# Hybrid forward pass: gated linear recurrence, RWKV recurrence and feed-forward blocks

A Trainium2 kernel in Tile, and a series of changes to it. Each change is traced through the code, then its result is given.

The kernel runs one sequence of 512 tokens and width 1024 through a gated linear recurrence, a feed-forward block, an RWKV layer and a second feed-forward block. In the RWKV layer `step(n)` walks 17 steps over chunks of 64 tokens: the tensor engine multiplies into single-bank PSUM tiles of tag `"bank"` with 8 slots, and the scalar and vector engines evacuate them into SBUF tiles such as `W`, `tu` and `svs`. Within a step, `prep_begin`, `prep_s` and `prep_t` build the operands for `n + 1`, while `fill` advances generators on three lanes. Each `tail` generator normalises a pair of chunks and writes the transposed result into `V`, a view of `self.x`. Dependencies tracked on tile bytes, together with the slots of each tag, order the engines.

## The inputs

The reference program's inputs, by name, type and shape:

~~~text
x: float32 [1, 512, 1024]
lru_norm: float32 [1, 1024]
lru_w_in: float32 [1, 1024, 2048]
lru_b_in: float32 [1, 2048]
lru_conv_w: float32 [1, 4, 1024]
lru_conv_b: float32 [1, 1024]
lru_gate_w: float32 [1, 2, 16, 64, 64]
lru_gate_b: float32 [1, 2, 16, 64]
lru_lambda: float32 [1, 1024]
lru_w_out: float32 [1, 1024, 1024]
lru_b_out: float32 [1, 1024]
rwkv_norm: float32 [1, 1024]
rwkv_mix: float32 [1, 6, 1024]
rwkv_w_rkv: float32 [1, 3, 1024, 1024]
rwkv_w0: float32 [1, 1024]
rwkv_w1: float32 [1, 1024, 64]
rwkv_w2: float32 [1, 64, 1024]
rwkv_a0: float32 [1, 1024]
rwkv_a1: float32 [1, 1024, 64]
rwkv_a2: float32 [1, 64, 1024]
rwkv_g1: float32 [1, 1024, 160]
rwkv_g2: float32 [1, 160, 1024]
rwkv_k_k: float32 [1, 1024]
rwkv_k_a: float32 [1, 1024]
rwkv_r_k: float32 [1, 16, 64]
rwkv_ln_w: float32 [1, 1024]
rwkv_ln_b: float32 [1, 1024]
rwkv_w_out: float32 [1, 1024, 1024]
ffn_norm: float32 [2, 1024]
ffn_w_up: float32 [2, 1024, 6144]
ffn_conv_w: float32 [2, 3, 3072]
ffn_conv_b: float32 [2, 3072]
ffn_w_down: float32 [2, 3072, 1024]
final_norm: float32 [1024]
~~~

## The kernel

This version passes the check below. Parts that the changes do not touch are left out, as marked.

~~~python
from contextlib import ExitStack
import concourse.bass as bass
import concourse.tile as tile
from concourse import mybir
from concourse.masks import make_identity
F32 = mybir.dt.float32
F32R = mybir.dt.float32r
AF = mybir.ActivationFunctionType
ALU = mybir.AluOpType
AX = mybir.AxisListType
PSUM = bass.MemoryType.PSUM
DRAM = bass.MemoryType.DRAM
P = 128
D = 1024
T = 512
KB = D // P
DFF = 3072
FB = DFF // P
C = 64
NC = T // C
EPS = 1e-6
GN_EPS = 64e-5
DECAY_C = 0.6065306597126334
N4 = 21
WARM2 = 4
WARM = 14
PARAMS = [
# ... lines 28 to 35 left out
class Kernel:
    def __init__(self, ctx, tc, I, out):
        self.ctx, self.tc, self.nc, self.I, self.out = ctx, tc, tc.nc, I, out
    def mm3(self, ps, w, x, start, stop):
# ... lines 40 to 44 left out
        nc.tensor.matmul(ps, wl, xh, start=False, stop=stop)
    def push(self, task, lane=0):
        self.tasks[lane].append(task)
    def background(self, n, lane=0):
        tasks = self.tasks[lane]
        self.due[lane] += n
        while self.due[lane] >= 1:
            self.due[lane] -= 1
            while tasks and next(tasks[0], None) is None:
                tasks.pop(0)
    def need(self, what):
        while what not in self.done:
            self.background(1)
    def drain(self):
        for lane, tasks in enumerate(self.tasks):
            while tasks:
                self.background(1, lane)
        self.due = [0, 0, 0]
    def bank(self, name="ps"):
        return self.psum.tile([P, 512], F32, tag="bank", name=name, bufs=8)
    def b4(self, dt, shape, name):
        return self.xsp.tile([P] + list(shape), dt, tag="b4", name=name, bufs=N4)
    def pair(self, name):
        t = self.b4(F32R, (2, T), name)
        return t[:, 0], t[:, 1]
    def split(self, src, hi, lo, dve=False):
        (self.nc.vector.tensor_copy if dve else self.nc.scalar.copy)(hi, src)
        self.nc.vector.tensor_tensor(lo, src, hi.bitcast(F32), ALU.subtract)
    def plan_weights(self):
        I = self.I
        plan = []
        def add(w, r0, c0, k=2):
            plan.append((w[r0 : r0 + k * P, c0 : c0 + D // k].rearrange("(k p) c -> p k c", p=P), k))
        def full(w, groups, rows=8):
            for g in groups:
                for k in range(0, rows, 2):
                    add(w, k * P, g * 512)
        def ffn(l):
            up, dn = I["ffn_w_up"][l], I["ffn_w_down"][l]
            def gu(third):
                for sub in range(2):
                    for half in range(2):
                        for k in range(0, 8, 2):
                            add(up, k * P, half * DFF + third * 1024 + sub * 512)
            def dd(third):
                for g in range(2):
                    for k in range(0, 8, 2):
                        add(dn, third * 1024 + k * P, g * 512)
# ... lines 93 to 162 left out
    def setup(self):
        self.tasks, self.due, self.done = ([], [], []), [0, 0, 0], set()
        nc, tc, ctx = self.nc, self.tc, self.ctx
        self.const = ctx.enter_context(tc.tile_pool(name="const", bufs=1))
        self.psum = ctx.enter_context(tc.tile_pool(name="psum", bufs=1, space=PSUM))
        self.xsp = ctx.enter_context(tc.tile_pool(name="xsp", bufs=1))
        dram = ctx.enter_context(tc.tile_pool(name="dram", bufs=1, space=DRAM))
        self.xd = dram.tile([P, KB, T], F32, name="xd")
        self.tgd = dram.tile([160, T], F32, name="tgd")
        c = self.const
        self.x = c.tile([P, KB, T], F32, name="x")
        self.ident = c.tile([P, P], F32, name="ident")
        make_identity(nc, self.ident)
        self.inv_d = c.tile([P, 1], F32, name="inv_d")
        nc.vector.memset(self.inv_d, 1.0 / D)
        self.mhalf = c.tile([P, 1], F32, name="mhalf")
        nc.scalar.mul(self.mhalf, self.inv_d, -0.5 * D)
        self.pv = c.tile([P, 4 * P], F32, name="pv")
# ... lines 181 to 186 left out
    def load_params(self):
        nc, I = self.nc, self.I
        raw = self.xsp.tile([P, 4, P], F32, tag="sq", name="pvraw", bufs=3)
# ... lines 190 to 202 left out
    def params_group(self, g):
        ps = self.bank("pvps")
        self.nc.tensor.transpose(ps[:, :P], self.pvraw[:, g, :], self.ident)
        self.nc.vector.tensor_copy(self.pv[:, g * P : (g + 1) * P], ps[:, :P])
    def params_rest(self):
# ... lines 208 to 211 left out
        self.om = self.const.tile([P, 48], F32, name="om")
        self.oka = self.const.tile([P, 8], F32, name="oka")
        self.nkk = self.const.tile([P, 8], F32, name="nkk")
# ... lines 215 to 218 left out
    def vec(self, name, i, n=1):
        c = self.col[name] + i
        return self.pv[:, c : c + n]
    def norm_begin(self):
        self.sqacc = self.xsp.tile([P, T], F32, tag="sq", name="sqacc", bufs=3)
    def norm_block(self, cb, gain, room=None):
# ... lines 225 to 231 left out
        else:
            sq = self.xsp.tile([P, T], F32, tag="sq", name="sq", bufs=3)
# ... lines 234 to 236 left out
    def norm_end(self, rbs):
# ... lines 238 to 241 left out
        ms = self.xsp.tile([P, 4], F32, tag="ms", name="ms", bufs=2)
        nc.vector.tensor_scalar(ms, ps[:, :4], EPS, None, ALU.add)
        yield from self.inverse_root(ms, rbs)
    def inverse_root(self, ms, rbs):
        nc = self.nc
        rs = self.xsp.tile([P, 4], F32, tag="rs", name="rs", bufs=2)
# ... lines 248 to 252 left out
        rb = self.xsp.tile([P, T], F32, tag="sq", name="rb", bufs=3)
# ... lines 254 to 256 left out
    def load_x(self):
# ... lines 258 to 260 left out
        ln = self.const.tile([P, 8], F32, name="ln")
        lnr = self.xsp.tile([P, T], F32, tag="sq", name="lnr", bufs=3)[0:8, 0:P]
# ... lines 263 to 274 left out
        def warm(n):
            for i in range(n):
                nc.tensor.transpose(ps[:, i % 4 * P : i % 4 * P + P], self.ident, self.ident)
# ... lines 278 to 281 left out
        self.ssq = self.const.tile([P, 4, 4], F32, name="ssq4")
# ... lines 283 to 292 left out
        def squares(i):
            for b in range(4):
                sq = self.xsp.tile([P, 256], F32, tag="sq", name="sqin", bufs=3)
                self.tc.keep_in_program_order(nc.scalar.activation(sq, xin[i][:, b, :], AF.Square, accum_out=self.ssq[:, b, i : i + 1]))
        return xs, block, squares, warm
    def lru(self):
        nc, tc, I = self.nc, self.tc, self.I
        xs, block, squares, warm = self.load_x()
        with tc.tile_pool(name="lru", bufs=1) as pool:
            def t(tag, bufs, dt=F32, n=T):
                return pool.tile([P, n], dt, tag=tag, name=tag, bufs=bufs)
# ... lines 304 to 307 left out
            def blocks():
                for cb in range(2, KB):
                    block(cb)
                    yield 1
            gh = pool.tile([P, 2, 8, P], F32R, name="gh")
            gl = pool.tile([P, 2, 8, P], F32R, name="gl")
            nsp, sp, hsp, cb2, nb = (pool.tile([P, 8], F32, name=n) for n in ("nsp8", "sp8", "hsp8", "cb2", "nb"))
            graws = []
            def gate_weights():
                lam = self.vec("lru_lambda", 0, 8)
                y, s, s2 = (pool.tile([P, 8], F32, name=n) for n in ("spy", "sps", "sps2"))
                nc.scalar.activation(y, lam, AF.Abs)
                nc.scalar.activation(y, y, AF.Exp, scale=-1.0)
                nc.vector.tensor_scalar(s, y, 2.0, None, ALU.add)
                nc.vector.reciprocal(s, s)
                nc.vector.tensor_tensor(s, s, y, ALU.mult)
                nc.vector.tensor_tensor(s2, s, s, ALU.mult)
                nc.vector.memset(sp, 1.0 / 17)
                yield 1
                for j in range(7, -1, -1):
                    nc.vector.tensor_tensor(sp, sp, s2, ALU.mult)
                    nc.vector.tensor_scalar(sp, sp, 1.0 / (2 * j + 1), None, ALU.add)
                yield 1
                nc.vector.tensor_tensor(sp, sp, s, ALU.mult)
                nc.vector.tensor_scalar(sp, sp, 16.0, None, ALU.mult)
                nc.vector.tensor_scalar(s, lam, -8.0, 0.0, ALU.mult, ALU.max)
                nc.vector.tensor_tensor(sp, sp, s, ALU.add)
                nc.vector.tensor_scalar(nsp, sp, -1.0, None, ALU.mult)
                nc.vector.tensor_scalar(hsp, sp, 0.5, None, ALU.mult)
                bu = self.vec("lru_b_in", 8, 8)
                nc.vector.tensor_tensor(cb2, self.vec("lru_conv_w", 0, 8), self.vec("lru_conv_w", 8, 8), ALU.add)
                for j in range(2, 4):
                    nc.vector.tensor_tensor(cb2, cb2, self.vec("lru_conv_w", 8 * j, 8), ALU.add)
                nc.vector.tensor_tensor(cb2, cb2, bu, ALU.mult)
                nc.vector.tensor_tensor(cb2, cb2, self.vec("lru_conv_b", 0, 8), ALU.add)
                nc.vector.tensor_scalar(nb, bu, -1.0, None, ALU.mult)
                yield 1
                yield from self.params_rest()
                for g in range(2):
                    graws.append(self.b4(F32, (8, P), "graw"))
                    nc.gpsimd.memset(graws[g], 0.0)
                    for e in range(2):
                        src = I["lru_gate_w"][0, g].rearrange("(b e) c d -> e c b d", e=2)[e]
                        nc.sync.dma_start(graws[g][e * 64 : (e + 1) * 64, :, e * 64 : (e + 1) * 64], src)
                    yield 1
                for g in range(2):
                    self.split(graws[g], gh[:, g], gl[:, g])
                    yield 1
            st, us, rbs, root = {}, {}, [], []
            def first(c):
                if c < 2:
                    squares(2 * c)
                    squares(2 * c + 1)
                    if c == 1:
                        self.params_group(0)
                        self.push(gate_weights())
                        ms = self.xsp.tile([P, 4], F32, tag="ms", name="ms", bufs=2)
# ... lines 365 to 370 left out
            def take(b, ps):
                u = us[b] = t("u", 4, n=T + 3)
                nc.vector.tensor_copy(u[:, 0:3], nb[:, b : b + 1].to_broadcast([P, 3]))
                nc.vector.tensor_tensor(u[:, 3:], ps, rbs[0], ALU.mult)
# ... lines 375 to 411 left out
            def branch(b, ps):
                yn[b] = t("yn", 4)
                nc.vector.tensor_tensor(yn[b], ps, rbs[0], ALU.mult)
            def gated(bs):
# ... lines 416 to 418 left out
                for b in bs:
# ... lines 420 to 423 left out
                    else:
                        ox = pool.tile([P, 2, T], F32R, tag="out", name="out", bufs=4)
# ... lines 426 to 440 left out
            def fin(b, ps):
                xb = self.x[:, b, :]
                nc.vector.scalar_tensor_tensor(xb, ps, self.vec("lru_b_out", b), xb, ALU.add, ALU.add)
                xs2[b] = self.norm_block(b, self.vec("ffn_norm", b))
# ... lines 445 to 447 left out
    def ffn(self, l, xs, finish, after=None):
        nc, tc = self.nc, self.tc
        last = l == 1
        with tc.tile_pool(name=f"ffn{l}", bufs=1) as pool:
            def t(tag, bufs, dt=F32, n=T):
                return pool.tile([P, n], dt, tag=tag, name=tag, bufs=bufs)
            rbs, norm = [], []
            gpads = [pool.tile([P, T + 2], F32, name=f"gpad{i}") for i in range(2)]
# ... lines 456 to 458 left out
            if last:
                xtok = pool.tile([P, 4, D], F32, name="xtok")
# ... lines 461 to 476 left out
            def gate_up(third):
                hid = []
                for sub in range(2):
# ... lines 480 to 491 left out
                    def up(o, ps):
# ... lines 493 to 497 left out
                        else:
                            hx = pool.tile([P, 2, T], F32R, tag="hid", name="hid", bufs=12)
# ... lines 500 to 553 left out
        def rows(name):
            return I[name][0].rearrange("(k p) c -> p k c", p=P)
        def scaled(t, raw, vec, i, n):
            v = vec[:, i * 8 : i * 8 + 8].unsqueeze(2).to_broadcast([P, KB, n])
            nc.vector.tensor_tensor(t, raw, v, ALU.mult)
# ... lines 559 to 590 left out
    def rwkv(self):
        nc, tc = self.nc, self.tc
        x = self.x
        with tc.tile_pool(name="rbig", bufs=1) as big:
            PC = big.tile([P, KB, NC], F32, name="PC")
            selk = big.tile([P, KB, 8], F32, name="selk")
            early = [big.tile([P, 2, 2, T], F32R, tag=f"LT{i}", name=f"early{i}", bufs=1) for i in range(2)]
            again = lambda name, *shape, dt=F32: big.tile([P] + list(shape), dt, tag=name, name=name, bufs=1)
            self.LT, self.big = lambda i: again(f"LT{i}", 32, C), big
            with tc.tile_pool(name="rl", bufs=1) as pool:
                AR, BK = ([again(f"{part}{i}", 4, 4, 4 * C) for i in range(2)] for part in ("AR", "BK"))
                mk, mr = self.rwkv_lora_k(pool, AR, BK, early)
            LTs = {}
            with tc.tile_pool(name="rk", bufs=1) as pool:
                mv = self.rwkv_krv(pool, mk, mr, AR, BK, PC, selk, LTs)
            with tc.tile_pool(name="rch", bufs=1) as pool:
                return self.rwkv_chunks(pool, mv, AR, BK, PC, selk, LTs, again)
    def mix(self, i, cb, at=None, late=False, dve=(False, False)):
        nc, h = self.nc, self.x
        mt = self.xsp.tile([P, T], F32, tag="sq", name="mt", bufs=3)
# ... lines 611 to 621 left out
    def mixes(self, i, out):
        for cb in range(len(out), KB):
            out.append(self.mix(i, cb, late=True, dve=(False, True) if i == 0 else (True, False)))
            yield 1
    @staticmethod
    def inner(t, b):
        return t[b // 4][:, b % 4, :, C : 3 * C].rearrange("p c (q t) -> p c q t", t=C)
    @staticmethod
    def outer(t, b):
        return t[b // 4][:, b % 4].rearrange("p c (q t) -> p c q t", t=C)[:, :, 0::3, :]
    @staticmethod
    def bytok(t):
        return t.rearrange("p (c q t) -> p c q t", q=2, t=C)
    def rwkv_lora(self, xs):
        nc = self.nc
        self.drain()
        L = self.lora
# ... lines 639 to 650 left out
        def mixes(n):
            for cb in range(len(self.mk), n):
                nc.vector.scalar_tensor_tensor(self.x[:, cb, :], self.x[:, cb, :], self.vec("rwkv_norm", cb), rbs[0], ALU.mult, ALU.mult)
                self.mk.append(self.mix(1, cb))
# ... lines 655 to 661 left out
    def rwkv_lora_k(self, pool, AR, BK, early):
        nc, I = self.nc, self.I
        (ps, rb), mk = self.first, self.mk
        def shifted(cur, old, name):
            f = pool.tile([P, T], F32, tag="lf", name=name, bufs=2)
            g = pool.tile([P, T + 1], F32, tag="lo", name=name, bufs=1)
# ... lines 668 to 672 left out
        tw, ta = pool.tile([P, T], F32R, name="tw"), pool.tile([P, T], F32R, name="ta")
# ... lines 674 to 681 left out
        def gate():
# ... lines 683 to 686 left out
            f2 = pool.tile([P, T], F32, tag="lf", name="lf2", bufs=2)[0:64]
            f3 = pool.tile([P, T + 1], F32, tag="lo", name="lf3", bufs=1)[0:32]
# ... lines 689 to 695 left out
        def second():
            keep = pool.tile([P, 2, C], F32, name="keep")
# ... lines 698 to 712 left out
            for b in range(KB):
# ... lines 714 to 717 left out
                sg = pool.tile([P, T], F32, tag="sg", name="sg", bufs=2)
                nc.scalar.activation(sg, ps, AF.Sigmoid, bias=self.vec("rwkv_w0", b))
                yield 1
                for c in range(4):
                    nc.vector.tensor_tensor_scan(AR[b // 4][:, b % 4, c, C : 3 * C], kp, sg[:, c * P : (c + 1) * P], 0.0, ALU.mult, ALU.add)
                ps = self.bank("l2a")
                nc.tensor.matmul(ps, ws[1][0][:, s], ta, start=True, stop=False)
                nc.tensor.matmul(ps, ws[1][1][64:128, s], ta[64:128, :], start=False, stop=True)
                nc.scalar.activation(self.inner(BK, b), self.bytok(ps), AF.Sigmoid, bias=self.vec("rwkv_a0", b))
                yield 1
        self.push(second())
        mr = []
        def rest():
            for cb in range(4):
                v = early[cb // 2]
                mr.append(self.mix(0, cb, (v[:, cb % 2, 0], v[:, cb % 2, 1]), dve=(False, True)))
                yield 1
        self.push(rest())
        self.push(gate())
        self.project(mk, lambda o, ps: nc.scalar.copy(self.outer(BK, o), self.bytok(ps)), rate=1.9)
        self.drain()
        return mk, mr
    def rwkv_krv(self, pool, mk, mr, AR, BK, PC, selk, LTs):
        nc = self.nc
        def t(tag, bufs):
            return pool.tile([P, T], F32, tag=tag, name=tag, bufs=bufs)
        sel = pool.tile([P, 4, 40], F32, name="sel")
        n8 = pool.tile([P, 4, 40], F32, name="n8")
        for m in (sel, selk, n8):
            nc.gpsimd.memset(m, 0.0)
        for e in range(2):
            hb = slice(e * 64, e * 64 + 64)
            for b in range(4):
                for part in (0, 32):
                    c = part + 2 * b + e
                    nc.gpsimd.memset(sel[hb, b, c : c + 1], 1.0)
            for b in range(KB):
                c = 2 * (b % 4) + e
                nc.gpsimd.tensor_copy(selk[hb, b, c : c + 1], self.vec("rwkv_r_k", b)[hb])
        psb = self.bank("back")
        for j in range(4):
            nc.tensor.transpose(psb[0:40, j * P : (j + 1) * P], sel[:, j, :], self.ident)
        back = self.b4(F32R, (4 * P,), "back")[0:40]
        nc.scalar.copy(back, psb[0:40, :])
        ppads = [pool.tile([P, NC, C + 1], F32, name=f"ppad{i}") for i in range(2)]
        for pp in ppads:
            nc.vector.memset(pp[:, :, 0:1], 1.0)
        bytok = self.bytok
        def prepare(g):
            ssq = self.bank("ssq")
            for j in range(4):
                b = g * 4 + j
                pad = ppads[b % 2]
                pp = pad.rearrange("p (c q) t -> p c q t", q=2)
                Lc, rr, a, ko = self.inner(AR, b), self.outer(AR, b), self.inner(BK, b), self.outer(BK, b)
                sq, pinv, fac, kp = t("tmp", 2), t("pinv", 2), t("fac", 1), t("kp", 1)
                nc.scalar.activation(bytok(pinv), Lc, AF.Exp, scale=DECAY_C)
                nc.scalar.activation(bytok(sq), ko, AF.Square, scale=self.vec("rwkv_k_k", b))
                nc.scalar.activation(bytok(fac), a, AF.Identity, bias=self.oka[:, b : b + 1], scale=self.vec("rwkv_k_a", b))
                nc.scalar.activation(pp[:, :, :, 1:], Lc, AF.Exp, scale=-DECAY_C)
                yield 1
                nc.tensor.matmul(ssq[0:8, :], sel[:, j, 0:8], sq, start=j == 0, stop=j == 3)
                nc.vector.tensor_tensor(bytok(kp), ko, bytok(pinv), ALU.mult)
                nc.vector.scalar_tensor_tensor(a, a, self.vec("rwkv_k_k", b), bytok(kp), ALU.mult, ALU.mult)
                yield 1
                (nc.vector.tensor_copy if g else nc.scalar.copy)(rr, pp[:, :, :, 1:])
                self.done.add(("r", b))
                nc.vector.tensor_tensor(Lc, ko, pp[:, :, :, 0:C], ALU.mult)
                nc.vector.tensor_tensor(ko, bytok(kp), bytok(fac), ALU.mult)
                nc.scalar.copy(PC[:, b, :], pad[:, :, C])
                yield 1
            ss = t("tmp", 2)[0:8]
            nc.scalar.copy(ss, ssq[0:8])
            yield 1
            pt = self.bank("sst")
            for c in range(4):
                nc.tensor.transpose(pt[:, c * 8 : c * 8 + 8], ss[:, c * P : (c + 1) * P], self.ident[0:8, 0:8])
            pv = pt[:, 0:32].rearrange("p (c h) -> p c h", h=8)
            nc.vector.tensor_scalar(n8[:, :, 0:8], pv, 1e-24, None, ALU.max)
            for part in (32, 0):
                nc.vector.reciprocal(n8[:, :, part : part + 8], n8[:, :, 0:8])
            yield 1
            pr = self.bank("rec")
            for c in range(4):
                nc.tensor.transpose(pr[0:40, c * P : (c + 1) * P], n8[:, c, :], self.ident)
            rec = self.b4(F32R, (T,), "rec")[0:40]
            nc.scalar.copy(rec, pr[0:40])
            nc.vector.tensor_tensor(rec[32:40], pr[32:40], rec[32:40].bitcast(F32), ALU.subtract)
            yield 1
            for j in range(4):
                b = g * 4 + j
                Lc = self.inner(AR, b)
                pb = self.bank("knb")
                nc.tensor.matmul(pb, back[:, j * P : (j + 1) * P], rec, start=True, stop=True)
                nc.vector.scalar_tensor_tensor(Lc, Lc, self.nkk[:, b : b + 1], bytok(pb), ALU.mult, ALU.mult)
                if j == 3:
                    self.done.add(("prepare", g))
                if j % 2:
                    yield 1
        def ev_r(b, ps):
            self.need(("r", b))
            rr = self.outer(AR, b)
            nc.vector.tensor_tensor(rr, bytok(ps), rr, ALU.mult)
        def trail(i, out, first):
            gen = self.mixes(i, out)
            return lambda c: [next(gen, None) for _ in range(first if c == 0 else 2)]
# ... lines 824 to 851 left out
    def solve(self, H, AR, BK, LTs):
# ... lines 853 to 856 left out
        O = self.b4(F32, (32, 32), "O")
        if H:
            v = self.big.tile([P, 2, 32, 32], F32, tag="LT1", name="DA", bufs=1)
# ... lines 860 to 881 left out
        if not H:
            A = self.b4(F32, (32, 32), "A")
        nc.vector.transpose(A, D0.rearrange("p u t -> p t u"))
        tmp = D0.rearrange("p u t -> p (u t)")
        X = self.b4(F32, (32, 32), "X")
# ... lines 887 to 895 left out
        LT = LTs[H] = self.LT(H)
# ... lines 897 to 921 left out
        for g in range(2):
            us = slice(g * 16, g * 16 + 16)
            pvs = [bank("ltp") for _ in range(2)]
            for u in range(16):
                for q in range(2):
                    nc.tensor.matmul(pvs[q][lo[q], u, :], m1[hi[q], g * 16 + u, :], LT[hi[q], g * 16 + u, 32:64], start=True, stop=True,
                                     tile_position=(q * 64 + 32, q * 64))
                if u == 7:
                    yield 1
# ... lines 931 to 933 left out
    def rwkv_chunks(self, pool, mv, AR, BK, PC, selk, LTs, again):
        nc, tc, I = self.nc, self.tc, self.I
        V = self.x.rearrange("p k t -> p (k t)").rearrange("p (c n) -> p c n", c=4)
        half = lambda i: slice(i * 64, i * 64 + 64)
        svs = [pool.tile([P, 4, 2, C], F32, name=f"sv{i}") for i in range(2)]
        rts = pool.tile([P, 4, C], F32, name="rts")
        e1 = pool.tile([P, 2, 2, C], F32, name="e1")
        decay = pool.tile([P, KB, 2, NC], F32, name="decay")
        for h in range(2):
            for e in range(2):
                nc.scalar.copy(decay[half(e), :, h, :], PC[half(h)])
        lnws = []
        four = lambda ps: ps.rearrange("p (i t) -> p i t", t=P)
        masks = pool.tile([P, 3, 2, C], F32, name="masks")
        nc.gpsimd.memset(masks, 1.0)
        for q in range(3):
            for e in range(2):
                for z in range(2):
                    m = masks[half(e), q, z, :]
                    nc.gpsimd.affine_select(m, m, [[1, C]], ALU.is_gt if z != q % 2 else ALU.is_ge, 0.0, base=0, channel_multiplier=-1)
        sets, ytok = {}, {}
        bons = [pool.tile([P, 4, 8], F32, name=f"bon{i}") for i in range(2)]
        def tokens(g):
            n = g * 256
            return self.project_tokens(mv, lambda e, ps: nc.scalar.copy(V[:, 2 * e : 2 * e + 2, n : n + 256], ps))
        def load_lnw(H):
            t = pool.tile([P, 8, C], F32, tag="lnw", name="lnw", bufs=1)
            nc.sync.dma_start(t.rearrange("p b i -> p (b i)"), I["rwkv_ln_w"][0, H * 512 : H * 512 + 512].unsqueeze(0).to_broadcast([P, 512]))
            lnws.append(t)
        def groups(n):
            out = []
            for g in range(2):
                m = n - g
                if 0 <= m < 2 * NC:
                    H, c = m // NC, m % NC
                    out.append((g, slice(2 * g, 2 * g + 2), H, c, c // 2, c % 2))
            return out
        def prep_begin(n):
            W, tu = self.b4(F32, (2, 4, P), "W"), self.b4(F32, (2, 4, P), "tu")
            sets[n] = (W, tu[:, 0], tu[:, 1])
            for g, bs, H, c, c2, q in groups(n):
                if c == 0:
                    nc.gpsimd.memset(svs[n % 2][half(1 - q), bs], 0.0)
        def prep_s(n):
            gs = groups(n)
            W = sets[n][0]
            pss = [four(self.bank("s")) for _ in range(2)]
            for i in range(2):
                for g, bs, H, c, c2, q in gs:
                    ch = slice(q * P, (q + 1) * P)
                    for h in range(2):
                        nc.tensor.matmul(pss[h][:, 2 * g + i, :], BK[H][half(h), 2 * g + i, c2, ch], AR[H][half(h), 2 * g + i, c2, ch],
                                         start=True, stop=True, tile_position=(h * 64, 0))
            q0, g0, k = gs[0][5], gs[0][0], len(gs)
            mask = masks[:, q0 : q0 + k].rearrange("p q z t -> p q (z t)").unsqueeze(2).to_broadcast([P, k, 2, P])
            two = lambda t: t[:, 2 * g0 : 2 * (g0 + k)].rearrange("p (g i) t -> p g i t", i=2)
            for h in range(2):
                nc.vector.tensor_tensor(two(W[:, h]), two(pss[h]), mask, ALU.mult)
        def prep_t(n):
            gs = groups(n)
            W, tok, uv = sets[n]
            pt = four(self.bank("tr"))
            for g, bs, H, c, c2, q in gs:
                for i in range(2 * g, 2 * g + 2):
                    nc.tensor.transpose(pt[:, i, :], BK[H][:, i, c2, q * P : (q + 1) * P], self.ident)
            bs = slice(gs[0][1].start, gs[-1][1].stop)
            nc.scalar.copy(tok[:, bs], pt[:, bs])
            for g, bs, H, c, c2, q in gs:
                bh = half(1 - q)
                for h in range(2):
                    part = lambda z: AR[H][half(h), bs, c2, q * P + z * C : q * P + (z + 1) * C]
                    tc.keep_in_program_order(nc.scalar.copy(W[bh, h, bs, bh], part(1 - q)))
                    if h == q:
                        nc.scalar.copy(rts[bh, bs], part(q))
                n0 = H * 512 + g * 256
                v = V[half(q), c2, n0 : n0 + 256].rearrange("p (i t) -> p i t", t=P)
                nc.scalar.copy(uv[half(q), bs], v)
                nc.vector.tensor_copy(svs[n % 2][half(q), bs].rearrange("p i h t -> p i (h t)"), v)
        def fill(i):
            for lane in range(3):
                self.background(self.fills[lane][i], lane)
        def step(n, between):
            gs = groups(n)
            W, tok, uv = sets.pop(n)
            sv = svs[n % 2]
            more = n < 2 * NC
            heads = [(i, h, G) for i in range(2) for h in range(2) for G in gs]
            by_head = lambda ps: ps[:, 0:256].rearrange("p (i h t) -> p i h t", h=2, t=C)
            flat = lambda t: t.rearrange("p i h t -> p i (h t)")
            pe = by_head(self.bank("pe"))
            for i, h, (g, bs, H, c, c2, q) in heads:
                bh = half(1 - q)
                nc.tensor.matmul(pe[bh, i, h], W[:, h, 2 * g + i, bh], sv[:, 2 * g + i, h], start=True, stop=True, tile_position=(0, 64 - q * 64))
            of = slice(0, P) if len(gs) == 2 else half(1 - gs[0][5])
            nc.scalar.copy(e1[of], pe[of])
            py = by_head(self.bank("py"))
            for i, h, (g, bs, H, c, c2, q) in heads:
                kh, bh, b = half(q), half(1 - q), 2 * g + i
                r = rts[bh, b] if h == q else AR[H][bh, b, c2, q * P + q * C : q * P + q * C + C]
                nc.tensor.matmul(py[kh, i, h], r, sv[bh, b, h], start=i + h == 0, stop=False,
                                 tile_position=(64 - q * 64, q * 64))
            if more:
                prep_begin(n + 1)
                prep_s(n + 1)
            between()
            fill(0)
            pu = by_head(self.bank("pu"))
            for i, h, (g, bs, H, c, c2, q) in heads:
                bh = half(1 - q)
                nc.tensor.matmul(pu[bh, i, h], LTs[H][bh, c2 * 8 + (2 * g + i) * 2 + h, :], e1[bh, i, h], start=True, stop=True,
                                 tile_position=(64 - q * 64, 64 - q * 64))
            for g, bs, H, c, c2, q in gs:
                bh = half(1 - q)
                nc.scalar.copy(uv[bh, bs], flat(pu[bh]))
            if more:
                prep_t(n + 1)
            fill(1)
            if any(c < NC - 1 for g, bs, H, c, c2, q in gs):
                pd = by_head(self.bank("pd"))
                for i, h, (g, bs, H, c, c2, q) in heads:
                    if c < NC - 1:
                        b = 2 * g + i
                        nc.tensor.matmul(pd[half(1 - q), i, h], tok[:, b, half(h)], uv[:, b, half(h)], start=True, stop=True, tile_position=(0, 64 - q * 64))
                for g, bs, H, c, c2, q in gs:
                    if c == NC - 1:
                        continue
                    kh, bh = half(q), half(1 - q)
                    Sn = svs[1 - n % 2][kh, bs]
                    w = decay[:, H * 4 + 2 * g : H * 4 + 2 * g + 2, :, c : c + 1].to_broadcast([P, 2, 2, C])
                    if c:
                        nc.vector.tensor_tensor(Sn, pd[bh], sv[bh, bs], ALU.add)
                        nc.vector.tensor_tensor(Sn, Sn, w[kh], ALU.mult)
                    else:
                        nc.vector.tensor_tensor(Sn, pd[bh], w[bh], ALU.mult)
            for i, h, (g, bs, H, c, c2, q) in heads:
                kh, b = half(q), 2 * g + i
                nc.tensor.matmul(py[kh, i, h], W[:, h, b, kh], uv[:, b, half(h)], start=False, stop=i + h == 2, tile_position=(0, q * 64))
            for g, bs, H, c, c2, q in gs:
                if g == 0 and q == 0:
                    ytok[H, c2] = pool.tile([P, 4, P], F32, tag="ytok", name="ytok", bufs=3)
                nc.scalar.copy(ytok[H, c2][half(q), bs], flat(py[half(q)]))
            fill(2)
        def tail(H, c2):
            y = ytok[H, c2].rearrange("p b (h i) -> p (b h) i", h=2)
            wide = lambda ap: ap.unsqueeze(2).to_broadcast([P, 8, C])
            sm = lambda name: self.xsp.tile([P, 8, C], F32, tag="sq", name=name, bufs=3)
            mu, var = (pool.tile([P, 8], F32, tag=k, name=k, bufs=2) for k in ("mu", "var"))
            self.need(("bonus", H))
            nc.vector.tensor_reduce(mu, y, AX.X, ALU.add)
            nc.vector.scalar_tensor_tensor(y, wide(mu), -1.0 / C, y, ALU.mult, ALU.add)
            sq = sm("ysq")
            nc.scalar.activation(sq, y, AF.Square)
            vv = V[:, c2, H * 512 : H * 512 + 512].rearrange("p (b i) -> p b i", i=C)
            bv = sm("bv")
            nc.gpsimd.tensor_tensor(bv, vv, wide(bons[H][:, c2, :]), ALU.mult)
            nc.vector.tensor_reduce(var, sq, AX.X, ALU.add)
            nc.vector.tensor_scalar(var, var, 1.0 / C, GN_EPS, ALU.mult, ALU.add)
            nc.gpsimd.tensor_tensor(mu, var, self.mhalf.to_broadcast([P, 8]), ALU.pow)
            yield 1
            tc.keep_in_program_order(nc.vector.tensor_tensor(y, y, wide(mu), ALU.mult))
            nc.vector.tensor_tensor(y, y, lnws[H], ALU.mult)
            nc.vector.tensor_tensor(y, y, bv, ALU.add)
            yield 1
            pz = self.bank("pz")
            for i in range(4):
                nc.tensor.transpose(pz[:, i * P : (i + 1) * P], ytok[H, c2][:, i, :], self.ident)
            for i in range(4):
                b = H * 4 + i
                nc.scalar.activation(V[:, c2, b * P : (b + 1) * P], pz[:, i * P : (i + 1) * P], AF.Identity, bias=self.vec("rwkv_ln_b", b))
            yield 1
        y = self.x.rearrange("p k t -> p (k t)").rearrange("p (c b t) -> p b c t", c=4, b=KB)
        xr = AR[0].rearrange("p b c w -> p (b c w)").rearrange("p (k t) -> p k t", t=T)
        ys, yv, g2 = {}, [], []
        def bonus(H):
            pn = self.bank("bon")
            for i in range(4):
                b = H * 4 + i
                pr = self.xsp.tile([P, T], F32, tag="sq", name="pr", bufs=3)
                nc.vector.tensor_tensor(self.bytok(pr), self.outer(AR, b), self.outer(BK, b), ALU.mult)
                yield 1
                nc.tensor.matmul(pn[0:8, :], selk[:, b, :], pr, start=i == 0, stop=i == 3)
            bt = self.xsp.tile([P, T], F32, tag="sq", name="bt", bufs=3)
            nc.scalar.copy(bt[0:8, :], pn[0:8, :])
            yield 1
            pt = self.bank("bont")
            for c in range(4):
                nc.tensor.transpose(pt[:, c * 8 : c * 8 + 8], bt[0:8, c * P : (c + 1) * P], self.ident[0:8, 0:8])
            nc.scalar.copy(bons[H], pt[:, 0:32].rearrange("p (c h) -> p c h", h=8))
            self.done.add(("bonus", H))
            yield 1
        def gate_weights():
            tg, tg2, w, w2 = (self.b4(F32, (n,), "g2raw") for n in (T, T, D, D))
            nc.sync.dma_start(tg, self.tgd[0:P, :])
            nc.sync.dma_start(w, I["rwkv_g2"][0, 0:P])
            for e in range(3):
                r = slice(e * 32, e * 32 + 32)
                nc.sync.dma_start(tg2[r], self.tgd[P:160, :])
                nc.sync.dma_start(w2[r], I["rwkv_g2"][0, P:160])
            for _ in range(6):
                yield 1
            tgs = self.pair("tgs")
            self.split(tg, *tgs)
            yield 1
            ts, ws = self.b4(F32R, (T,), "tgs2")[0:96], self.b4(F32R, (D,), "g2s")[0:96]
            for t, raw, r in ((ts, tg2, slice(32, 64)), (ws, w2, slice(64, 96))):
                nc.scalar.copy(t, raw[0:96])
                nc.vector.tensor_tensor(t[r], raw[r], t[r].bitcast(F32), ALU.subtract)
            yield 1
            wp = self.b4(F32R, (D,), "g2h"), self.b4(F32R, (D,), "g2l")
            self.split(w, *wp)
            g2.extend([tgs, ts, wp, ws])
            yield 1
        def gate_mm(b):
            tgs, ts, (ah, al), ws = g2
            s = slice(b * P, (b + 1) * P)
            ps = self.bank("pgt")
            self.mm3(ps, (ah[:, s], al[:, s]), tgs, True, False)
            nc.tensor.matmul(ps, ws[:, s], ts, start=False, stop=True)
            return ps
        def gate_mul(b, ps):
            yb = self.xsp.tile([P, T], F32, tag="sq", name="yg", bufs=3)
            nc.vector.tensor_tensor(yb.rearrange("p (c t) -> p c t", c=4), y[:, b], ps.rearrange("p (c t) -> p c t", c=4), ALU.mult)
            if b % 4 == 0:
                yv.append(again(f"BK{b // 4}", 4, 2, T, dt=F32R))
            ys[b] = yv[-1][:, b % 4, 0], yv[-1][:, b % 4, 1]
            self.split(yb, *ys[b])
        def first_half():
            for b in range(4):
                gate_mul(b, gate_mm(b))
                yield 1
            nc.sync.dma_start(xr, self.xd)
            xs = [ys[b] for b in range(4)]
            def ev(b, ps):
                nc.vector.tensor_tensor(xr[:, b, :], xr[:, b, :], ps, ALU.add)
            for g in range(4):
                yield from self.project_gen(xs, lambda o, ps: ev(g * 2 + o, ps), 2, 4, 4)
        N = 2 * NC
        load_lnw(0)
        for g in range(2):
            if g:
                self.push(self.solve(1, AR, BK, LTs), 2)
            for i, _ in enumerate(tokens(g)):
                self.background(0.5)
# ... lines 1177 to 1182 left out
        for g in range(2, 4):
            self.push(tokens(g), 1)
        while self.tasks[0]:
            self.background(2.2)
            self.background(0.6, 1)
            self.background(0, 2)
        self.push(bonus(0))
        self.push(gate_weights())
        self.push(bonus(1))
        self.fills = ((1.2, 1.1, 0.2), (1.0, 0.9, 1.9), (1.4, 2.0, 2.1))
        tails = []
        for n in range(N + 1):
            while n == NC - 1 and self.tasks[1]:
                self.background(1, 1)
            if n == NC:
                self.drain()
                self.fills = ((2.9, 0.5, 2.3), (0.9, 0, 1.6), (0, 0, 0))
            if n == NC + 1:
                load_lnw(1)
            step(n, lambda: [next(t) for t in tails])
            m = n - 1
            if m > 0 and m % 2:
                tails.append(tail(m // NC, m % NC // 2))
                next(tails[0])
            elif tails:
                next(tails.pop())
            if n == NC + 1:
                self.push(first_half(), 1)
        gp = [gate_mm(b) for b in range(4, 8)]
        self.background(5.9, 1)
        next(tails[0])
        next(tails.pop())
        self.background(1.1, 1)
        gate_mul(4, gp[0])
        self.drain()
        for i in range(1, 4):
            gate_mul(4 + i, gp[i])
        self.norm_begin()
        xs = {}
        def fin(b, ps):
            nc.vector.tensor_tensor(self.x[:, b, :], xr[:, b, :], ps, ALU.add)
            xs[b] = self.norm_block(b, self.vec("ffn_norm", 8 + b))
        yb = [ys[4 + b] for b in range(4)]
        for g in range(4):
            self.project(yb, lambda o, ps: fin(g * 2 + o, ps), 2, 4, 4)
        return xs
    def run(self):
# ... lines 1230 to 1234 left out
        def spill(b, t):
            nc.sync.dma_start(self.xd[:, b, :], self.x[:, b, :])
            if b < 4:
                w = t("hid", 12, F32R, 2 * T)
                room = w[:, 0:T], w[:, T:]
            else:
                tag, n = (("ge", 5), ("ge", 5), ("cv", 2), ("un", 2))[b - 4]
                room = t(tag, n, F32R), t(tag, n, F32R)
            hs.append(self.norm_block(b, self.vec("rwkv_norm", b), room))
        self.ffn(0, xs, spill, lambda: self.rwkv_lora(hs))
        xs = self.rwkv()
        fgs = []
        def finish(b, n, xt, pool):
            if not fgs:
                fgs.append(pool.tile([P, D], F32, name="fg"))
                nc.gpsimd.dma_start(fgs[0], self.I["final_norm"].unsqueeze(0).to_broadcast([P, D]))
                fgs.append(pool.tile([P, 4, 6], F32, name="fss"))
# ... lines 1252 to 1254 left out
            sq = self.xsp.tile([P, T], F32, tag="sq", name="fsq", bufs=3)
# ... lines 1256 to 1258 left out
            else:
                nc.vector.tensor_tensor(ss[:, 3:4], ss[:, 3:4], ss[:, part : part + 1], ALU.add)
            last = b == 3
            if last:
                nc.vector.tensor_tensor(xt[:, n], xt[:, n], fg[:, n], ALU.mult)
            if not end:
                return
            nc.gpsimd.tensor_tensor(ss[:, 4:5], ss[:, 3:4], self.mhalf, ALU.pow)
            for i in range(2):
                c = slice(i * 512, i * 512 + 512)
                if not last:
                    nc.vector.scalar_tensor_tensor(xt[:, c], xt[:, c], ss[:, 4:5], fg[:, c], ALU.mult, ALU.mult)
                elif i:
                    nc.vector.tensor_scalar(xt[:, c], xt[:, c], ss[:, 4:5], None, ALU.mult)
                else:
                    nc.scalar.mul(xt[:, c], xt[:, c], ss[:, 4:5])
                (nc.sync if i else nc.scalar).dma_start(self.out[0, b * P : (b + 1) * P, c], xt[:, c])
        self.ffn(1, xs, finish)
def hybrid_kernel(tc, I, out):
    with ExitStack() as ctx:
        Kernel(ctx, tc, I, out).run()
_INS = ["x", "lru_norm", "lru_w_in", "lru_b_in", "lru_conv_w", "lru_conv_b", "lru_gate_w", "lru_gate_b", "lru_lambda",
        "lru_w_out", "lru_b_out", "rwkv_norm", "rwkv_mix", "rwkv_w_rkv", "rwkv_w0", "rwkv_w1", "rwkv_w2", "rwkv_a0",
        "rwkv_a1", "rwkv_a2", "rwkv_g1", "rwkv_g2", "rwkv_k_k", "rwkv_k_a", "rwkv_r_k", "rwkv_ln_w", "rwkv_ln_b",
        "rwkv_w_out", "ffn_norm", "ffn_w_up", "ffn_conv_w", "ffn_conv_b", "ffn_w_down", "final_norm"]
def kernel(**inputs):
    import numpy as _np
    import concourse.bacc as _bacc
    from concourse.bass_utils import run_bass_kernel_spmd as _run
    nc = _bacc.Bacc("TRN2", target_bir_lowering=False, num_devices=1)
    arrays, aps = {}, {}
    for name in _INS:
        a = _np.ascontiguousarray(inputs[name])
        arrays[f"in_{name}_dram"] = a
        aps[name] = nc.dram_tensor(f"in_{name}_dram", a.shape, mybir.dt.from_np(a.dtype), kind="ExternalInput").ap()
    out = nc.dram_tensor("out_0_dram", (1, T, D), F32, kind="ExternalOutput").ap()
    with tile.TileContext(nc) as tc:
        hybrid_kernel(tc, aps, out)
    r = _run(nc, [arrays], core_ids=[0])
    return r.results[0]["out_0_dram"]
~~~

## The check

Each version is built for the chip and then run in the instruction-level simulator with its race detector on. The run must end, and the outputs must be finite and agree with the reference within bounds. A version can fail by a data race (a PSUM bank conflict among them), a semaphore race, a deadlock, NaN or inf, wrong values, a read of memory that it has not written, or a refusal by the build. The simulator fills memory that was never written with NaN and refuses most reads of bytes that still belong to an earlier tile. Tile gives a tile its slot at its first write; tiles of one tag take their slots in the order in which the code first writes them, while other ready work may be reordered; a deadlock over slots is found when the kernel is built.

## Change 1, to the kernel above

~~~diff
--- before.py
+++ after.py
@@ -949,6 +949,8 @@
         for q in range(3):
             for e in range(2):
                 for z in range(2):
+                    if e == z == 1 - q % 2:
+                        continue
                     m = masks[half(e), q, z, :]
                     nc.gpsimd.affine_select(m, m, [[1, C]], ALU.is_gt if z != q % 2 else ALU.is_ge, 0.0, base=0, channel_multiplier=-1)
         sets, ytok = {}, {}
@@ -979,11 +981,14 @@
             W = sets[n][0]
             pss = [four(self.bank("s")) for _ in range(2)]
             for i in range(2):
-                for g, bs, H, c, c2, q in gs:
-                    ch = slice(q * P, (q + 1) * P)
-                    for h in range(2):
-                        nc.tensor.matmul(pss[h][:, 2 * g + i, :], BK[H][half(h), 2 * g + i, c2, ch], AR[H][half(h), 2 * g + i, c2, ch],
-                                         start=True, stop=True, tile_position=(h * 64, 0))
+                for part in range(2):
+                    for g, bs, H, c, c2, q in gs:
+                        for h in range(2):
+                            b, z = 2 * g + i, 1 - q if part else q
+                            row = slice(q * P + z * C, q * P + z * C + C)
+                            col = slice(0, P) if z == q else half(q)
+                            nc.tensor.matmul(pss[h][half(z), b, col], BK[H][half(h), b, c2, row], AR[H][half(h), b, c2, q * P + col.start : q * P + col.stop],
+                                             start=True, stop=True, tile_position=(h * 64, z * 64))
             q0, g0, k = gs[0][5], gs[0][0], len(gs)
             mask = masks[:, q0 : q0 + k].rearrange("p q z t -> p q (z t)").unsqueeze(2).to_broadcast([P, k, 2, P])
             two = lambda t: t[:, 2 * g0 : 2 * (g0 + k)].rearrange("p (g i) t -> p g i t", i=2)
@@ -1026,22 +1031,19 @@
                 nc.tensor.matmul(pe[bh, i, h], W[:, h, 2 * g + i, bh], sv[:, 2 * g + i, h], start=True, stop=True, tile_position=(0, 64 - q * 64))
             of = slice(0, P) if len(gs) == 2 else half(1 - gs[0][5])
             nc.scalar.copy(e1[of], pe[of])
-            py = by_head(self.bank("py"))
-            for i, h, (g, bs, H, c, c2, q) in heads:
-                kh, bh, b = half(q), half(1 - q), 2 * g + i
-                r = rts[bh, b] if h == q else AR[H][bh, b, c2, q * P + q * C : q * P + q * C + C]
-                nc.tensor.matmul(py[kh, i, h], r, sv[bh, b, h], start=i + h == 0, stop=False,
-                                 tile_position=(64 - q * 64, q * 64))
             if more:
                 prep_begin(n + 1)
                 prep_s(n + 1)
             between()
             fill(0)
-            pu = by_head(self.bank("pu"))
+            pu, py = by_head(self.bank("pu")), by_head(self.bank("py"))
             for i, h, (g, bs, H, c, c2, q) in heads:
-                bh = half(1 - q)
-                nc.tensor.matmul(pu[bh, i, h], LTs[H][bh, c2 * 8 + (2 * g + i) * 2 + h, :], e1[bh, i, h], start=True, stop=True,
+                kh, bh, b = half(q), half(1 - q), 2 * g + i
+                nc.tensor.matmul(pu[bh, i, h], LTs[H][bh, c2 * 8 + b * 2 + h, :], e1[bh, i, h], start=True, stop=True,
                                  tile_position=(64 - q * 64, 64 - q * 64))
+                r = rts[bh, b] if h == q else AR[H][bh, b, c2, q * P + q * C : q * P + q * C + C]
+                tc.keep_in_program_order(nc.tensor.matmul(py[kh, i, h], r, sv[bh, b, h], start=i + h == 0, stop=False,
+                                                          tile_position=(64 - q * 64, q * 64)))
             for g, bs, H, c, c2, q in gs:
                 bh = half(1 - q)
                 nc.scalar.copy(uv[bh, bs], flat(pu[bh]))
~~~

The change splits the `prep_s` products into 64-row matmuls, skips some `affine_select` calls on `masks`, and issues the first `py` matmuls interleaved with those of `pu`. Two things are to be checked: whether every `pss` element that the mask multiply reads has been written for that tile, and whether each `W` block left unmasked is overwritten by `prep_t` before `step` reads it.

For one `b`, part 0 has `z == q` and `col = slice(0, P)`, so it writes `pss[h][half(q), b, 0:128]`. Part 1 has `z = 1 - q` and `col = half(q)`, so it writes 64 rows by 64 columns. Together that is 64·128 + 64·64 = 12288 of 16384 elements; partitions `half(1 - q)`, columns `half(1 - q)` get nothing. The multiply reads `two(pss[h])`: all 128 partitions and all 128 columns of each `b`.

`bank("s")` takes a slot of tag `"bank"`, whose earlier tiles include the `knb` tiles of `prepare`, each written over all 512 columns. In the missing block the bytes still belong to such an earlier tile, and the read is refused.

The skipped masks satisfy `e == z == 1 - q % 2`: the same block, left at 1.0. `prep_t` overwrites it in `W` with `part(1 - q)`, and `step` reads that `W` only in its next call, so this place holds. A chip would replace the stale products before using them; only the simulator's rule is broken.

Verdict: it reads memory that it has not written, or goes out of bounds.

Result: the version read memory that it had not written, or went out of bounds.

~~~text
RuntimeError: Attempt to read data for psum tensor s_5585 (id: 190) accessed memory that's potentially conflicting with
  - knb_5400 (line 64, 
~~~

## Change 2, to the kernel above

~~~diff
--- before.py
+++ after.py
@@ -752,8 +752,7 @@
                     c = part + 2 * b + e
                     nc.gpsimd.memset(sel[hb, b, c : c + 1], 1.0)
             for b in range(KB):
-                c = 2 * (b % 4) + e
-                nc.gpsimd.tensor_copy(selk[hb, b, c : c + 1], self.vec("rwkv_r_k", b)[hb])
+                nc.gpsimd.tensor_copy(selk[hb, b, e : e + 1], self.vec("rwkv_r_k", b)[hb])
         psb = self.bank("back")
         for j in range(4):
             nc.tensor.transpose(psb[0:40, j * P : (j + 1) * P], sel[:, j, :], self.ident)
@@ -765,6 +764,7 @@
         bytok = self.bytok
         def prepare(g):
             ssq = self.bank("ssq")
+            sqs = []
             for j in range(4):
                 b = g * 4 + j
                 pad = ppads[b % 2]
@@ -776,7 +776,9 @@
                 nc.scalar.activation(bytok(fac), a, AF.Identity, bias=self.oka[:, b : b + 1], scale=self.vec("rwkv_k_a", b))
                 nc.scalar.activation(pp[:, :, :, 1:], Lc, AF.Exp, scale=-DECAY_C)
                 yield 1
-                nc.tensor.matmul(ssq[0:8, :], sel[:, j, 0:8], sq, start=j == 0, stop=j == 3)
+                sqs.append(sq)
+                for i in (j - 1, j) if j % 2 else ():
+                    nc.tensor.matmul(ssq[32 * i : 32 * i + 32, :], sel[:, 0, 0:32], sqs[i], start=True, stop=True, tile_position=(0, 32 * i))
                 nc.vector.tensor_tensor(bytok(kp), ko, bytok(pinv), ALU.mult)
                 nc.vector.scalar_tensor_tensor(a, a, self.vec("rwkv_k_k", b), bytok(kp), ALU.mult, ALU.mult)
                 yield 1
~~~

The change places `rwkv_r_k` in column `e` of `selk` for every block, and has `prepare` issue its `ssq` matmuls in pairs, each into its own 32 partitions. Two things are to be checked: whether `ssq[0:8]`, as copied to `ss`, holds all eight heads' sums in the order `n8` needs, and whether `bonus` still accumulates each head into its own row of `pn[0:8]`.

`sel[:, 0, 0:32]` has ones only in columns 0 and 1, since block 0 gives `c = part + 2 * b + e` with `b = 0`. The matmul for block `i` therefore puts its two head sums in rows `32 * i` and `32 * i + 1` of `ssq` and zeros in its other rows. `nc.scalar.copy(ss, ssq[0:8])` takes rows 0 to 7: two heads of block 0 and six zeros.

The max with 1e-24 lifts those six to 1e-24, and the reciprocals put 1e24 in `n8`. Through `rec` and `back`, `pb` is 1e24 for `j` = 1, 2 and 3, and `Lc` in `AR` is scaled by it. `solve` takes `AR`, though most of its arithmetic is left out above: one factor of 1e24 fits fp32, but where two meet the product is 1e48, above 3.4e38, and nonfinite. The printed recurrence would reach that as well, since `pe` multiplies these rows, copied into `W`, by a state that carries the factor after the first chunk.

In `bonus`, column `e` for every block adds four blocks into rows 0 and 1 of `pn`, a second fault. It yields finite wrong sums, and `bonus(0)` is pushed only after `prepare` has spoiled `AR` for `solve`.

Verdict: it produces NaN or inf.

Result: the version produced NaN or inf.

~~~text
NonfiniteError: D0_4963 has 2880 nonfinite elements, 37.5%
~~~

## Change 3, to the kernel above

~~~diff
--- before.py
+++ after.py
@@ -979,11 +979,14 @@
             W = sets[n][0]
             pss = [four(self.bank("s")) for _ in range(2)]
             for i in range(2):
-                for g, bs, H, c, c2, q in gs:
-                    ch = slice(q * P, (q + 1) * P)
-                    for h in range(2):
-                        nc.tensor.matmul(pss[h][:, 2 * g + i, :], BK[H][half(h), 2 * g + i, c2, ch], AR[H][half(h), 2 * g + i, c2, ch],
-                                         start=True, stop=True, tile_position=(h * 64, 0))
+                for part in range(2):
+                    for g, bs, H, c, c2, q in gs:
+                        for h in range(2):
+                            b, z = 2 * g + i, 1 - q if part else q
+                            row = slice(q * P + z * C, q * P + z * C + C)
+                            col = slice(0, P) if z == q else half(q)
+                            nc.tensor.matmul(pss[h][half(z), b, col], BK[H][half(h), b, c2, row], AR[H][half(h), b, c2, q * P + col.start : q * P + col.stop],
+                                             start=True, stop=True, tile_position=(h * 64, z * 64))
             q0, g0, k = gs[0][5], gs[0][0], len(gs)
             mask = masks[:, q0 : q0 + k].rearrange("p q z t -> p q (z t)").unsqueeze(2).to_broadcast([P, k, 2, P])
             two = lambda t: t[:, 2 * g0 : 2 * (g0 + k)].rearrange("p (g i) t -> p g i t", i=2)
@@ -1026,22 +1029,19 @@
                 nc.tensor.matmul(pe[bh, i, h], W[:, h, 2 * g + i, bh], sv[:, 2 * g + i, h], start=True, stop=True, tile_position=(0, 64 - q * 64))
             of = slice(0, P) if len(gs) == 2 else half(1 - gs[0][5])
             nc.scalar.copy(e1[of], pe[of])
-            py = by_head(self.bank("py"))
-            for i, h, (g, bs, H, c, c2, q) in heads:
-                kh, bh, b = half(q), half(1 - q), 2 * g + i
-                r = rts[bh, b] if h == q else AR[H][bh, b, c2, q * P + q * C : q * P + q * C + C]
-                nc.tensor.matmul(py[kh, i, h], r, sv[bh, b, h], start=i + h == 0, stop=False,
-                                 tile_position=(64 - q * 64, q * 64))
             if more:
                 prep_begin(n + 1)
                 prep_s(n + 1)
             between()
             fill(0)
-            pu = by_head(self.bank("pu"))
+            pu, py = by_head(self.bank("pu")), by_head(self.bank("py"))
             for i, h, (g, bs, H, c, c2, q) in heads:
-                bh = half(1 - q)
-                nc.tensor.matmul(pu[bh, i, h], LTs[H][bh, c2 * 8 + (2 * g + i) * 2 + h, :], e1[bh, i, h], start=True, stop=True,
+                kh, bh, b = half(q), half(1 - q), 2 * g + i
+                nc.tensor.matmul(pu[bh, i, h], LTs[H][bh, c2 * 8 + b * 2 + h, :], e1[bh, i, h], start=True, stop=True,
                                  tile_position=(64 - q * 64, 64 - q * 64))
+                r = rts[bh, b] if h == q else AR[H][bh, b, c2, q * P + q * C : q * P + q * C + C]
+                tc.keep_in_program_order(nc.tensor.matmul(py[kh, i, h], r, sv[bh, b, h], start=i + h == 0, stop=False,
+                                                          tile_position=(64 - q * 64, q * 64)))
             for g, bs, H, c, c2, q in gs:
                 bh = half(1 - q)
                 nc.scalar.copy(uv[bh, bs], flat(pu[bh]))
~~~

The change splits each `prep_s` product into two 64-row matmuls with chosen column ranges, and moves the first `py` matmuls after `prep_s(n + 1)`, interleaved with those of `pu`. Two things are to be checked: whether the moved `py` matmuls still read `rts` and `sv` before either is rewritten, and whether the matmuls in `prep_s` write every `pss` element that the mask multiply reads.

The moved `py` matmuls read `rts` and `sv = svs[n % 2]`. `rts` is written only in `prep_t`, and `prep_t(n + 1)` stands after the loop that now holds them. `prep_begin(n + 1)` clears parts of `svs[(n + 1) % 2]`, and `prep_t(n + 1)` and `Sn = svs[1 - n % 2]` write that same other buffer. Both operands are intact when read, so this place holds.

In `prep_s`, part 0 writes partitions `half(q)` over columns 0 to 127. Part 1 writes partitions `half(1 - q)` over columns `half(q)` only. No matmul writes the 64 by 64 block at partitions `half(1 - q)`, columns `half(1 - q)`. The multiply takes `two(pss[h])`, which spans every partition and column of each `b`.

An `s` tile reuses a slot of tag `"bank"`, whose earlier tiles include the `knb` of `prepare`. The unwritten block still holds such a tile's bytes, so the read is refused. On a chip `prep_t` would overwrite that block of `W` with `part(1 - q)` before use; only the simulator's rule is broken.

Verdict: it reads memory that it has not written, or goes out of bounds.

Result: the version read memory that it had not written, or went out of bounds.

~~~text
RuntimeError: Attempt to read data for psum tensor s_5588 (id: 190) accessed memory that's potentially conflicting with
  - knb_5400 (line 64, 
~~~

## Change 4, to the kernel above

~~~diff
--- before.py
+++ after.py
@@ -979,11 +979,15 @@
             W = sets[n][0]
             pss = [four(self.bank("s")) for _ in range(2)]
             for i in range(2):
-                for g, bs, H, c, c2, q in gs:
-                    ch = slice(q * P, (q + 1) * P)
-                    for h in range(2):
-                        nc.tensor.matmul(pss[h][:, 2 * g + i, :], BK[H][half(h), 2 * g + i, c2, ch], AR[H][half(h), 2 * g + i, c2, ch],
-                                         start=True, stop=True, tile_position=(h * 64, 0))
+                for part in range(3):
+                    for g, bs, H, c, c2, q in gs:
+                        for h in range(2):
+                            b, z = 2 * g + i, 1 - q if part else q
+                            row = slice(q * P + z * C, q * P + z * C + C)
+                            col = (slice(0, P), half(q), half(1 - q))[part]
+                            w = self.ident[half(h), half(h)] if part == 2 else BK[H][half(h), b, c2, row]
+                            nc.tensor.matmul(pss[h][half(z), b, col], w, AR[H][half(h), b, c2, q * P + col.start : q * P + col.stop],
+                                             start=True, stop=True, tile_position=(h * 64, z * 64))
             q0, g0, k = gs[0][5], gs[0][0], len(gs)
             mask = masks[:, q0 : q0 + k].rearrange("p q z t -> p q (z t)").unsqueeze(2).to_broadcast([P, k, 2, P])
             two = lambda t: t[:, 2 * g0 : 2 * (g0 + k)].rearrange("p (g i) t -> p g i t", i=2)
@@ -1026,22 +1030,19 @@
                 nc.tensor.matmul(pe[bh, i, h], W[:, h, 2 * g + i, bh], sv[:, 2 * g + i, h], start=True, stop=True, tile_position=(0, 64 - q * 64))
             of = slice(0, P) if len(gs) == 2 else half(1 - gs[0][5])
             nc.scalar.copy(e1[of], pe[of])
-            py = by_head(self.bank("py"))
-            for i, h, (g, bs, H, c, c2, q) in heads:
-                kh, bh, b = half(q), half(1 - q), 2 * g + i
-                r = rts[bh, b] if h == q else AR[H][bh, b, c2, q * P + q * C : q * P + q * C + C]
-                nc.tensor.matmul(py[kh, i, h], r, sv[bh, b, h], start=i + h == 0, stop=False,
-                                 tile_position=(64 - q * 64, q * 64))
             if more:
                 prep_begin(n + 1)
                 prep_s(n + 1)
             between()
             fill(0)
-            pu = by_head(self.bank("pu"))
+            pu, py = by_head(self.bank("pu")), by_head(self.bank("py"))
             for i, h, (g, bs, H, c, c2, q) in heads:
-                bh = half(1 - q)
-                nc.tensor.matmul(pu[bh, i, h], LTs[H][bh, c2 * 8 + (2 * g + i) * 2 + h, :], e1[bh, i, h], start=True, stop=True,
+                kh, bh, b = half(q), half(1 - q), 2 * g + i
+                nc.tensor.matmul(pu[bh, i, h], LTs[H][bh, c2 * 8 + b * 2 + h, :], e1[bh, i, h], start=True, stop=True,
                                  tile_position=(64 - q * 64, 64 - q * 64))
+                r = rts[bh, b] if h == q else AR[H][bh, b, c2, q * P + q * C : q * P + q * C + C]
+                tc.keep_in_program_order(nc.tensor.matmul(py[kh, i, h], r, sv[bh, b, h], start=i + h == 0, stop=False,
+                                                          tile_position=(64 - q * 64, q * 64)))
             for g, bs, H, c, c2, q in gs:
                 bh = half(1 - q)
                 nc.scalar.copy(uv[bh, bs], flat(pu[bh]))
~~~

The change splits each `prep_s` product into three 64-row matmuls, one with a block of `self.ident` as weights, and interleaves the first `py` matmuls with those of `pu`. Two things are to be checked: whether the three parts cover all of `pss` that the mask multiply reads and `prep_t` then sets the identity-fed block of `W`, and whether the `py` accumulation groups survive the interleaving.

For one `b`, part 0 writes partitions `half(q)` over 128 columns, part 1 writes `half(1 - q)` by `half(q)`, and part 2 writes `half(1 - q)` by `half(1 - q)`. That is 8192 + 4096 + 4096 = 16384 elements, all that `two(pss[h])` reads for the groups in `gs`. A later `start=True` in the bank clears only bits, as the Trainium skill's page "PSUM — Partial Sum Buffer" states, so earlier parts keep their data. In `W`, `prep_t` then copies `part(1 - q)` over exactly the block that part 2 fed, and `step` reads it in its next call.

`pu` and `py` are separate 2 KiB banks, so a `start=True` in `pu` leaves the bits of `py` alone. In `py` the two groups have opposite `q` and write different 64-partition halves. Each half opens with `start=i + h == 0`; the other three column blocks overwrite cleared bits, and the closing matmuls add. `rts` is rewritten only later, in `prep_t(n + 1)`, and the preparation writes the other `svs` buffer. `py` takes its bank later than in the version it starts from, so slot demand does not grow.

Verdict: it passes the check.

Result: the version passed the check.
